# A change to a kernel

A Trainium2 kernel in raw Bass. Each change is traced through the code before it is run; then its result is given, and at the end why.

## The inputs

From the reference program:

~~~python
D_MODEL = 1024
BATCH = 1
SEQ = 256
DEPTH = 2
DEC_BATCH = 8
DEC_SEQ = 4
PAST_LEN = 2048
PAGE_SIZE = 128
N_GDN_HEADS = 4
GDN_HEAD_DIM = 128
GDN_WIDTH = N_GDN_HEADS * GDN_HEAD_DIM
GDN_CONV_WIDTH = 4
GDN_CHUNK = 64
CONF_WIDTH = D_MODEL - GDN_WIDTH
CONF_GROUPS = 4
CONF_KERNEL = 31
D_FF_DENSE = 2816
N_EXPERTS = 8
TOP_K = 2
D_FF_EXPERT = 3584
MOE_BLOCK = 128
N_DENSE_LAYERS = (DEPTH + 1) // 2
N_MOE_LAYERS = DEPTH // 2
N_MOD = 6
RMS_EPS = 1e-6
LN_EPS = 1e-5
QKV_WIDTH = 3 * GDN_WIDTH
IN_WIDTH = QKV_WIDTH + GDN_WIDTH + 2 * N_GDN_HEADS + 2 * CONF_WIDTH
kernel_name = "hybrid_gdn_conformer_adaln_moe_step"
~~~

The reference program's inputs, by name, type and shape:

~~~text
x_prompt: float32 [1, 256, 1024]
x_sample: float32 [8, 4, 1024]
c_prompt: float32 [1, 1024]
c_sample: float32 [8, 1024]
state_gdn: float32 [2, 8, 4, 128, 128]
state_gdn_conv: float32 [2, 8, 3, 1536]
state_conf_conv: float32 [2, 8, 30, 512]
w_ada: float32 [2, 1024, 6144]
b_ada: float32 [2, 6144]
g_norm1: float32 [2, 1024]
g_norm2: float32 [2, 1024]
w_in: float32 [2, 1024, 3080]
w_gdn_conv: float32 [2, 4, 1536]
a_log: float32 [2, 4]
dt_bias: float32 [2, 4]
g_gdn_out: float32 [2, 128]
w_conf_dw: float32 [2, 31, 512]
b_conf_dw: float32 [2, 512]
g_conf_ln: float32 [2, 512]
b_conf_ln: float32 [2, 512]
w_out: float32 [2, 1024, 1024]
w_ff_gate: float32 [1, 1024, 2816]
w_ff_up: float32 [1, 1024, 2816]
w_ff_down: float32 [1, 2816, 1024]
w_router: float32 [1, 1024, 8]
b_router: float32 [1, 8]
w_exp_gate: float32 [1, 8, 1024, 3584]
w_exp_up: float32 [1, 8, 1024, 3584]
w_exp_down: float32 [1, 8, 3584, 1024]
g_final: float32 [1024]
~~~

## The kernel

This version passes the check below. Parts that the changes do not touch are left out, as marked.

~~~python
from contextlib import ExitStack
import numpy as np
import concourse.bass as bass
from concourse import mybir
F32 = mybir.dt.float32
F32R = mybir.dt.float32r
I32 = mybir.dt.int32
ACT = mybir.ActivationFunctionType
ALU = mybir.AluOpType
AX = mybir.AxisListType
P = 128
D = 1024
KD = D // P
DEPTH = 2
TP, NB, TD = 256, 8, 4
TS = NB * TD
T = TP + TS
NC_ = 1 + NB
H = 4
QKV_T = 3 * H
CW = 4
CK = 31
CT = 4
MODS = 6
FT = 2816 // P
NE = 8
FC = 3584 // 512
# ... lines 28 to 33 left out
NRAW, NSPLIT, LEAD = 6, 3, 2
N_ADA, N_IN, N_OUT, N_UP, N_DOWN = 24, 12, 4, FT, FT * KD // 16
PER_EXPERT = FC * 6
# ... lines 37 to 44 stand in the diff
SEQUENCE = sum((ada_pair_keys(*p) for p in ADA_HEAD), [])
for _l in range(DEPTH):
    for _i in range(N_IN):
        SEQUENCE.append(("in", _l, _i))
        if _i in ADA_BEHIND[_l]:
            SEQUENCE += ada_pair_keys(*ADA_BEHIND[_l][_i])
    if _l == 0:
        SEQUENCE += [("up", 0, _i) for _i in range(LEAD)]
    SEQUENCE += [("out", _l, _i) for _i in range(N_OUT)]
    if _l == 0:
# ... lines 55 to 60 stand in the diff
STORED = [("ada", l, v) for l in range(DEPTH) for v in range(N_ADA)]
STORED += [(_kind, l, i) for l in range(DEPTH) for _kind, _n in (("in", N_IN), ("out", N_OUT)) for i in range(_n)]
STORED += [("up", 0, i) for i in range(N_UP)] + [("down", 0, i) for i in range(N_DOWN)]
STORED_AT = {key: n for n, key in enumerate(STORED)}
U_OUT = [STORED_AT["out", l, 0] for l in range(DEPTH)]
# ... lines 66 to 68 left out
SPLIT_UNITS = [u for u, key in enumerate(SEQUENCE) if is_split(key)]
SPLIT_AT = {u: n for n, u in enumerate(SPLIT_UNITS)}
ADA_AT = {u: n for n, u in enumerate(u for u, key in enumerate(SEQUENCE) if key[0] == "ada")}
OUT_CONF, OUT_GDN = range(2), range(2, 4)
CONF_AT = {LANDS["out", l, i]: KD * l + 4 * (i + 1) for l in range(DEPTH) for i in OUT_CONF}
OUT_AT = {LANDS["out", l, i]: N_OUT * l + 2 * (i - 1) for l in range(DEPTH) for i in OUT_GDN}
def out_unit(d, conf):
# ... lines 76 to 82 stand in the diff
def in_unit(l, i):
    return STORED_AT["in", l, i]
def ada_unit_of(l, v):
# ... lines 86 to 92 left out
IN_COLS = sum(_conf, []) + [m * P for m in range(QKV_T)] + [COL_Z + h * P for h in range(H)]
COLUMNS_IN = 316
N_CONV = QKV_T // 2
TAPS_IN = [[0, 0, 25, 8, 16, 8, 17, 13, 9, 4, 8, 5, 5, 6], [0, 0, 24, 8, 16, 13, 11, 10, 14, 3, 8, 6, 5, 6]]
SUMS_IN = {3: 0, 5: 1, 7: 2, 11: 3}
ACT_ROWS = (0, 1, 2), (4, 5)
# ... lines 99 to 104 stand in the diff
        order += [("g", c, 0), ("g", c, 1), ("u", c, 0), ("u", c, 1)]
        if c >= 1:
            order += [("d", c - 1, 0), ("d", c - 1, 1)]
# ... lines 108 to 174 left out
def later(value, it=None, per=0):
    return value if it is None else it * per + value
def program(nc, units, x_in, c_in, par_in, const_in, gdn_in, qst_in, cst_in,
            y_out, gdnp_out, gdns_out, qst_out, cst_out):
    ctx = ExitStack()
    with ctx:
# ... lines 181 to 197 left out
        mod = [keep(f"mod{l}", MODS * KD * NC_) for l in range(DEPTH)]
        gain = [keep(f"gain{i}", KD * NC_) for i in range(2 * DEPTH)]
        rstd = keep("rstd", T)
        cstat = keep("cstat", KD * P // 4)
        sg = keep("sg", 2 * T)
        ctmp = keep("ctmp", 2 * COLUMNS_IN)
        small = keep("small", 576)
        posT = keep("posT", T)
# ... lines 206 to 236 left out
        S = at("S", r0 + 78336, H * P)
# ... lines 238 to 264 left out
        ye_hi = at("ye_hi", r0 + 20480, D, F32R)
        ye_lo = at("ye_lo", r0 + 24576, D, F32R)
# ... lines 267 to 272 left out
        ps = ctx.enter_context(nc.psum_tensor("ps", [P, 8, 512], F32))
# ... lines 274 to 281 left out
        wgt, posm = (cut(small, 512 + 32 * i, 3 * NE + 1) for i in range(2))
        m1, m2, rs3, cnt, npf, npf2 = (cut(small, 352 + 8 * i, 8) for i in range(6))
        row_after = cut(small, 402, 1)
        pslot = [cut(small, 400 + i, 1) for i in range(2)]
        stmp = [cut(small, 416, 32), cut(small, 480, 32)]
        def pc(name, lo=0, n=None):
            a, b = PCOL[name]
            return par[:, a + lo:(b if n is None else a + lo + n)]
        def cc(name, rows=P, cols=None):
            a, b = CCOL[name]
            return con[0:rows, a:(b if cols is None else a + cols)]
# ... lines 293 to 302 left out
        sem = lambda name: ctx.enter_context(nc.semaphore(name))
# ... lines 304 to 306 left out
        unit_used, ada_used, out_used, in_used = sem("unit_used"), sem("ada_used"), sem("out_used"), sem("in_used")
# ... lines 308 to 313 left out
        dve_step, act_step = sem("dve_step"), sem("act_step")
        cs_ready, cstat_ready, expa_ready = sem("cs_ready"), sem("cstat_ready"), sem("expa_ready")
        row_ready, modT_ready, mod_ready = sem("row_ready"), sem("modT_ready"), sem("mod_ready")
        x_ready, sq_ready, ss_ready, rstd_ready = sem("x_ready"), sem("sq_ready"), sem("ss_ready"), sem("rstd_ready")
        hf_ready, hhi_ready, hlo_ready = sem("hf_ready"), sem("hhi_ready"), sem("hlo_ready")
        rated, hf_rows, hf_samples = sem("rated"), sem("hf_rows"), sem("hf_samples")
# ... lines 320 to 327 left out
        router_ready, parts_done = sem("router_ready"), sem("parts_done")
        WEIGHTS, LOGIT_PARTS = 1, 2
# ... lines 330 to 333 left out
        rates_done, rates_copied = sem("rates_done"), sem("rates_copied")
# ... lines 335 to 350 left out
        wq_ready, rest_ready, swq_done, swq_copied, vx_ready, sst_in, sst_done, sst_ready = (
            sem(n) for n in ("wq_ready", "rest_ready", "swq_done", "swq_copied", "vx_ready", "sst_in", "sst_done", "sst_ready"))
# ... lines 353 to 365 left out
        yhi_ready, ylo_ready, scat_done, facc_added, pass_step = (
            sem(n) for n in ("yhi_ready", "ylo_ready", "scat_done", "facc_added", "pass_step"))
        tiles = {}
        uses, done = [0] * 4, [0]
        def place(key, bank, unit=None, used=None):
# ... lines 371 to 404 left out
        for l in range(DEPTH):
            PAIRS_DONE[l, 0] = _n
            _n += len(ADA_BEHIND[l]) + (len(ADA_NORM[2]) if l else 0)
# ... lines 408 to 414 stand in the diff
        AT_AT, PM_AT, Q_AT = ((4, 0), (6, 0), (3, 0)), ((4, 0), (6, 0), (3, 128)), ((5, 0), (7, 0), (3, 256))
        block = ctx.enter_context(nc.Block())
        @block.sync
        def _(sp):
            sp.dma_start(cs[:, :], c_in).then_inc(c_loaded, 16)
            def load(u, index, it=None, per=0, first=False):
                at_ = sp.snap(index * (P * UNIT)) if it is not None else index * (P * UNIT)
                before = u - NRAW
                if not first and before in ADA_AT:
                    sp.wait_ge(ada_used, ADA_AT[before] + 1)
# ... lines 425 to 430 left out
                elif not first:
                    sp.wait_ge(lo_split, later(SPLIT_AT[before] + 1 if before < U_MOE else before - MOE_SHIFT + 1, it, per))
# ... lines 433 to 472 left out
        def _(pool):
# ... lines 474 to 483 left out
            def sample_rows(n):
                shift = mod3[n // 2][:, 3 * (n % 2)]
                for half in range(2):
                    ks = slice(4 * half, 4 * half + 4)
                    sample = lambda t: t[:, ks, TP:T].rearrange("p k (b t) -> p k b t", t=TD)
                    pool.wait_ge(rated, 2 * (n - 1) + half + 1)
                    pool.tensor_tensor(sample(hf3), sample(sq3), per_token(gain3[n][:, ks]), ALU.mult).then_inc(hf_samples, 1)
                    pool.wait_ge(hf_samples, 4 * (n - 1) + 2 * half + 1)
                    pool.tensor_tensor(sample(hf3), sample(hf3), per_token(shift[:, ks]), ALU.add).then_inc(hf_samples, 1)
            pool.wait_ge(par_loaded, 16)
            pool.wait_ge(masks_loaded, 16)
            for l in range(DEPTH):
# ... lines 496 to 535 left out
                for h in range(H):
                    pool.wait_ge(sst_ready, H * l + h + 1)
# ... lines 538 to 540 left out
            pool.wait_ge(st_out, 64 * DEPTH)
# ... lines 542 to 547 left out
            pool.memset(pt_sel[1][:, :].bitcast(F32), 0.0).then_inc(ylo_ready, 1)
            pool.wait_ge(p_out, 16 * DEPTH)
        @block.scalar
        def _(act):
            step = Steps(act, act_step)
            def split_hi(s, it=None, per=0):
                u = unit_of(s)
                act.wait_ge(raw_in[u % NRAW], later(16 * (u // NRAW + 1), it, per // NRAW * 16))
                if s >= NSPLIT:
                    act.wait_ge(unit_used, later(s - NSPLIT + 1, it, per))
                act.activation(whi[s % NSPLIT][:, :], raw[u % NRAW][:, :], ACT.Copy).then_inc(hi_split, 1)
# ... lines 559 to 563 left out
            def wait_tile(key, it=None, per=0):
                bank, use, (s, v) = tiles[key]
                act.wait_ge(s, later(v, it, per))
# ... lines 567 to 597 left out
            def round_h(n):
                for half in range(2):
                    ks = slice(4 * half, 4 * half + 4)
                    wait_hf(act, n, half)
                    act.activation(hi3[:, ks], hf3[:, ks], ACT.Copy).then_inc(hhi_ready, 1)
# ... lines 603 to 609 left out
            def project_in(l):
# ... lines 611 to 614 left out
                for i in range(N_IN):
                    if i == 3:
                        act.wait_ge(rates_done, l + 1)
                        act.activation(ctmp[:, 0:T], ps[:, 4, 0:T], ACT.Copy).then_inc(rates_copied, 1)
# ... lines 619 to 630 left out
                    if i == N_IN - 2:
                        act.wait_ge(modT_ready, PAIRS_DONE[l, 1])
# ... lines 633 to 644 left out
                    if i in CONF_UNITS:
# ... lines 646 to 650 left out
                        act.activation(sg[:, 0:T], ps[:, bank, 0:T], ACT.Sigmoid).then_inc(bank_free[bank], 1)
                    elif i < I_Z:
                        if i == I_QKV:
                            act.wait_ge(pads_in, 32 * (l + 1))
                        for s in range(2):
# ... lines 656 to 658 left out
                            act.activation(qp3[:, m, QSAMP:QPAD].rearrange("p (b s) -> p b s", s=QSEG)[:, :, CW - 1:QSEG],
                                           seqs(ps[:, bank]), ACT.Copy).then_inc(bank_free[bank], 1)
                        for s in range(2):
# ... lines 662 to 666 left out
                            act.activation(convs[m % 4][:, 0:QOUT], qp3[:, m, 0:QOUT], ACT.Copy,
                                           scale=pc(f"wq{l}", m * CW, 1)).then_inc(conv_first, 1)
# ... lines 669 to 678 left out
            def token_gates(l):
# ... lines 680 to 685 left out
                act.activation(t0, t0, ACT.Ln, bias=cc("one")).then_inc(sp_ready, 1)
# ... lines 687 to 697 left out
            def rates_sample(l):
# ... lines 699 to 702 left out
                act.activation(srs, srs, ACT.Exp, scale=-0.5).then_inc(qrs_ready, 1)
            def gate_rows(l, b, blk_i, n):
                src = gg[0:n, blk_i * H:(blk_i + 1) * H].unsqueeze(2).to_broadcast([n, H, P])
                act.activation(heads(gate_room[b], n, P), src, ACT.Copy).then_inc(gb_ready, 1)
# ... lines 707 to 718 left out
            def copy_at(l, b, blk_i, n):
                act.wait_ge(at_done, 3 * l + blk_i + 1)
                act.activation(heads(blk[b]["AT"], n, n), bank_heads(AT_AT[blk_i], n, n), ACT.Copy).then_inc(at_copied, 1)
            def copy_pm(l, b, blk_i, n, q):
                act.wait_ge(pm_done, 13 * l + q + 1)
                act.activation(heads(blk[b]["PM"], n, n), bank_heads(PM_AT[blk_i], n, n), ACT.Copy).then_inc(pm_copied, 1)
            def negate_w(l):
                act.wait_ge(w_done, l + 1)
                act.activation(heads(blk[1]["PM"], P, P), bank_heads(6, P, P), ACT.Copy, scale=-1.0).then_inc(nw_ready, 1)
            def copy_vn(l, b, n, bank):
                act.wait_ge(vn_done, 3 * l + b + 1)
                act.activation(heads(vn[b], n, P), bank_heads(bank, n, P), ACT.Copy).then_inc(vn_ready, 1)
            def copy_o(l, b):
                act.wait_ge(o_done, 3 * l + b + 1)
                act.activation(kt(oall, H)[:, :, b * P:b * P + P], bank_heads(5, P, P), ACT.Copy).then_inc(o_copied, 1)
# ... lines 734 to 748 left out
            def mixer(l):
                for i in range(len(LEVELS)):
                    for b in range(2):
                        copy_pm(l, b, b, P, 2 * i + b)
                    if i == 0:
# ... lines 754 to 760 stand in the diff
                        rates_conf(l, i // 2 - 1)
                    if i == 2:
# ... lines 763 to 767 left out
                for c in range(CT):
                    last = act.activation(kt(yc, CT)[:, c], kt(yc, CT)[:, c], ACT.Silu, bias=pc(f"bln{l}", c, 1),
                                          scale=pc(f"gln{l}", c, 1))
# ... lines 771 to 783 left out
                for s in range(2):
                    act.activation(swq[:, s * H * TS:(s + 1) * H * TS].rearrange("p (n t) -> p n t", t=TD),
                                   ps[:, 0, 0:2 * H * TS].rearrange("p (n s t) -> p n s t", s=2, t=TD)[:, :, s],
                                   ACT.Copy).then_inc(swq_copied, 1)
# ... lines 788 to 814 left out
            def up(i, it=None):
                split_hi(S_UP + i + LEAD, it, 6)
                bank, use, (s, v) = tiles[("up", i, 0)]
                act.wait_ge(s, later(v, it, 6))
                ub, uu, _ = tiles[("up", i, 1)]
                act.wait_ge(bank_free[ub], later(uu, it, 3))
                act.activation(sg[:, (i % 2) * T:(i % 2) * T + T], ps[:, bank, 0:T], ACT.Silu).then_inc(bank_free[bank], 1)
                act.wait_ge(bank_free[ub], later(uu + 1, it, 3))
                dst = act_hi[:, i * T:(i + 1) * T] if it is None else act_hi[:, bass.ds(it * (6 * T) + i * T, T)]
                act.activation(dst, ctmp[:, (i % 2) * 316:(i % 2) * 316 + T], ACT.Copy).then_inc(ahi_ready, 1)
# ... lines 825 to 839 left out
            for b in range(3):
                n = TS if b == 2 else P
                if b == 2:
                    act.wait_ge(pad_ready, DEPTH + 1)
# ... lines 844 to 849 stand in the diff
                if part < 2:
                    act.wait_ge(gx_done, g * 2 + part + 1)
                    act.activation(xe[:, part * 512:(part + 1) * 512], ps[:, bank, :], ACT.Copy).then_inc(gx_copied, 1)
# ... lines 853 to 858 stand in the diff
                for pair in range(NE // 2):
                    for q in range(2):
                        it = p_ * NE + pair * 2 + q
                        def round_hidden(c):
                            act.wait_ge(eT_done, it * FC + c + 1)
                            act.activation(at_hi[c % 2][:, :], ps[:, 4, :], ACT.Copy).then_inc(eahi_ready, 1)
# ... lines 865 to 870 stand in the diff
                                if c >= 2:
                                    act.wait_ge(eg_prod, it * FC + c - 1)
                                act.activation(sge[c % 2][:, :], ps[:, c % 2, :], ACT.Silu).then_inc(eg_gate, 1)
                                if c:
# ... lines 875 to 885 stand in the diff
            step = Steps(dve, dve_step)
            def split_lo(s, it=None, per=0):
                dve.wait_ge(hi_split, later(s + 1, it, per))
                dve.tensor_tensor(wlo[s % NSPLIT][:, :], raw[unit_of(s) % NRAW][:, :], whi[s % NSPLIT][:, :].bitcast(F32),
                                  ALU.subtract).then_inc(lo_split, 1)
# ... lines 891 to 895 left out
            def wait_tile(key, it=None, per=0):
                bank, use, (s, v) = tiles[key]
                dve.wait_ge(s, later(v, it, per))
# ... lines 899 to 905 stand in the diff
                g9 = pc(f"g{1 + second}{l}").unsqueeze(2).to_broadcast([P, KD, NC_])
                dve.scalar_tensor_tensor(gain3[2 * l + second], mod3[l][:, 1 + 3 * second], 1.0, g9, ALU.add, ALU.mult)\
                    .then_inc(mod_ready, 1)
            def rate(n, half):
                ks = slice(4 * half, 4 * half + 4)
                step(dve.tensor_tensor(sq3[:, ks], x3[:, ks], rstd[:, :].unsqueeze(1).to_broadcast([P, 4, T]), ALU.mult))
            def norm(n):
# ... lines 913 to 920 left out
                for half in range(2):
                    ks = slice(4 * half, 4 * half + 4)
# ... lines 923 to 935 left out
                    dve.tensor_tensor(sample(hf3), sample(hf3), per_token(shift[:, ks]), ALU.add).then_inc(hf_ready, 1)
                for half in range(2 if n < 3 else 0):
                    ks = slice(4 * half, 4 * half + 4)
                    dve.wait_ge(hhi_ready, 2 * n + half + 1)
                    dve.tensor_tensor(lo3[:, ks], hf3[:, ks], hi3[:, ks].bitcast(F32), ALU.subtract).then_inc(hlo_ready, 1)
            def conf_taps(l, first, end):
                for n in range(first, end):
# ... lines 943 to 953 left out
                    dve.scalar_tensor_tensor(y, cp3[:, c, j:j + TP], w, y, ALU.mult, ALU.add).then_inc(tap_prompt, 1)
            def sample_taps(l, c):
# ... lines 956 to 958 left out
                dve.tensor_scalar(y, y, pc(f"bc{l}", c, 1), None, ALU.add).then_inc(taps_summed, 1)
# ... lines 960 to 976 left out
            def project_in(l):
# ... lines 978 to 981 left out
                for i in range(N_IN):
# ... lines 983 to 995 left out
                    if i in CONF_UNITS:
# ... lines 997 to 1002 left out
                        dve.tensor_tensor(dst, seqs(ps[:, bank]), seqs(sg), ALU.mult).then_inc(bank_free[bank], 1)
# ... lines 1004 to 1031 left out
            def decay_rates(l):
# ... lines 1033 to 1037 left out
                dve.scalar_tensor_tensor(gg, t1, -1.0, pc(f"alog{l}"), ALU.mult, ALU.mult).then_inc(g_ready, 1)
# ... lines 1039 to 1065 left out
            def inverse_lower(l, b, blk_i, n):
# ... lines 1067 to 1070 left out
                dve.tensor_tensor(L, wide("ident"), L, ALU.subtract).then_inc(low_ready, 1)
            def inverse_upper(l, b, blk_i, n):
# ... lines 1073 to 1078 left out
                dve.tensor_tensor(LT, wide("ident"), LT, ALU.subtract).then_inc(linit_ready, 1)
            def inverse_level(l, b, blk_i, n, q, s, final):
# ... lines 1081 to 1090 left out
                dve.tensor_tensor(half(LT, 1), half(LT, 1), half(ps[0:n, bank, c:c + H * n], 1), ALU.subtract).then_inc(l_ready, 1)
# ... lines 1092 to 1107 left out
            def center_conf(l, t):
# ... lines 1109 to 1112 left out
                dve.scalar_tensor_tensor(y, ps[:, 0:2, 0:T], -1.0 / P, y, ALU.mult, ALU.add).then_inc(cent_ready, 1)
# ... lines 1114 to 1129 left out
            def mixer(l):
# ... lines 1131 to 1135 left out
                for i in range(len(LEVELS)):
# ... lines 1137 to 1141 left out
                    if i == 1:
# ... lines 1143 to 1147 left out
                        for s, first in enumerate((H, 0)):
# ... lines 1149 to 1152 left out
                        scale_rows(l, 0, P, ((kd[0], 2, eaf), (vb[0], 3, beta)))
                    if i == 2:
                        scale_conf(l, 0)
# ... lines 1156 to 1162 stand in the diff
                        decayed_q(l)
                products(l, 2, 2, TS)
# ... lines 1165 to 1177 left out
                for h in range(H):
                    s = heads(S, P, P)[:, h]
                    last = dve.scalar_tensor_tensor(s, s, glb1[:, h:h + 1], bank_heads(6, P, P)[:, h], ALU.mult, ALU.add)
# ... lines 1181 to 1183 left out
                dve.tensor_scalar(kd[2][:, 0:P], ps[:, 4, 0:P], row_after, None, ALU.mult).then_inc(kv_ready, 1)
                dve.wait_ge(kv_ready, 4 * l + 4)
# ... lines 1186 to 1192 stand in the diff
                dve.wait_ge(o_done, 3 * l + 3)
                dve.wait_ge(qd_ready, 2 * l + 2)
                dve.tensor_tensor(kt(oall, H)[:, :, TP:T], bank_heads(5, P, TS),
                                  swq[:, H * TS:2 * H * TS].rearrange("p (h n) -> p h n", h=H), ALU.add)\
# ... lines 1197 to 1202 left out
            def spread(l):
                dve.wait_ge(vn_ready, 3 * l + 3)
                v = ps[:, 4, 2 * P:3 * P].unsqueeze(1).to_broadcast([P, NB, P])
                dve.tensor_tensor(vx[:, :].rearrange("p (b n) -> p b n", b=NB), v,
                                  cc("seqp").unsqueeze(2).to_broadcast([P, NB, P]), ALU.mult).then_inc(vx_ready, 1)
            def new_states(l, half):
                dve.wait_ge(sst_done, 2 * l + half + 1)
                for h in range(H):
# ... lines 1211 to 1214 left out
                    if half:
                        last.then_inc(sst_ready, 1)
# ... lines 1217 to 1224 left out
            def add_gated(src, gate, d, read, done=x_ready):
# ... lines 1226 to 1231 left out
                dve.tensor_tensor(seqs(x3[:, d]), seqs(x3[:, d]), tmp, ALU.add).then_inc(done, 1)
            dve.memset(cstat[:, :], 0.0).then_inc(cs_ready, 1)
# ... lines 1234 to 1239 left out
            dve.wait_ge(ada_used, 2 * len(ADA_HEAD))
# ... lines 1241 to 1255 left out
            def up(i, it=None):
# ... lines 1257 to 1259 left out
                dve.wait_ge(bank_free[gb], later(gu + 1, it, 3))
                dve.wait_ge(s, later(v, it, 6))
# ... lines 1262 to 1264 left out
                dve.wait_ge(ahi_ready, later(i + 1, it, 6))
                cols = slice(i * T, (i + 1) * T) if it is None else bass.ds(it * (6 * T) + i * T, T)
                dve.tensor_tensor(act_lo[:, cols], tmp, act_hi[:, cols].bitcast(F32), ALU.subtract).then_inc(alo_ready, 1)
# ... lines 1268 to 1274 left out
            for i in range(N_DOWN):
                if i + LEAD < N_DOWN:
                    split_lo(S_DOWN + i + LEAD)
                while d < KD and (FT * (d + 1) - 1) // 16 == i:
                    residual(("down", d), 0, 5, d)
                    d += 1
# ... lines 1281 to 1294 stand in the diff
            step(dve.tensor_tensor(lg[:, 0:2 * NE], ps[:, 7, 0:2 * NE], pc("br", 0, 2 * NE), ALU.add))
            step(dve.tensor_tensor(lg[0:TS, 2 * NE:3 * NE], ps[0:TS, 7, 2 * NE:3 * NE], pc("br", 2 * NE, NE)[0:TS], ALU.add))
            g3 = lambda t: t.rearrange("p (b e) -> p b e", e=NE)
            one = lambda t: t[:, 0:3]
            wide = lambda t: one(t).unsqueeze(2).to_broadcast([P, 3, NE])
            step(dve.tensor_reduce(one(m1), g3(lg), AX.X, ALU.max))
            dve.tensor_tensor(g3(lg), g3(lg), wide(m1), ALU.subtract).then_inc(lsub_ready, 1)
            dve.wait_ge(lexp_ready, 1)
            step(dve.tensor_reduce(one(rs3), g3(ex), AX.X, ALU.add))
            step(dve.reciprocal(one(rs3), one(rs3)))
            step(dve.tensor_tensor(g3(ex), g3(ex), wide(rs3), ALU.mult))
            for top, hot in ((m1, o1), (m2, o2)):
                step(dve.tensor_reduce(one(top), g3(ex), AX.X, ALU.max))
                step(dve.tensor_tensor(g3(scr), g3(ex), wide(top), ALU.is_equal))
                step(dve.tensor_tensor(scr, scr, cc("rank"), ALU.mult))
# ... lines 1310 to 1316 left out
            dve.tensor_scalar(sel[:, 2 * NE:3 * NE], sel[:, 2 * NE:3 * NE], cc("valid"), None, ALU.mult).then_inc(routed, 1)
# ... lines 1318 to 1321 left out
            def token_low(b):
                n = TS if b == 2 else P
                dve.wait_ge(tok_hi_ready, b + 1)
                if b == 2:
                    dve.wait_ge(pad_ready, DEPTH + 1)
# ... lines 1327 to 1329 left out
                dve.tensor_tensor(dst.rearrange("p (a n) -> p a n", a=2),
                                  ps[0:n, 2 * b:2 * b + 2, :],
                                  tok_hi[0:n, b * D:(b + 1) * D].bitcast(F32).rearrange("p (a n) -> p a n", a=2),
                                  ALU.subtract).then_inc(tok_lo_ready, 1)
# ... lines 1334 to 1338 left out
            dve.tensor_scalar(posm, posm, -1000.0, None, ALU.add).then_inc(routed, 1)
# ... lines 1340 to 1346 left out
            dve.tensor_copy(posT[0:NE, :], ps[0:NE, 7, 0:T]).then_inc(routed, 1)
            dve.wait_ge(routed, TURNED)
            dve.wait_ge(pad_ready, DEPTH + 1)
            dve.wait_ge(ylo_ready, 1)
            def select(e):
                for b in range(3):
                    dve.tensor_scalar(pe_sel[:, b * P:(b + 1) * P], cc("iota"), posm[:, bass.ds(e + b * NE, 1)],
                                      None, ALU.is_equal)
                dve.tensor_scalar(pos_e[:, :], posT[:, :], cc("eye8")[:, bass.ds(e, 1)], None, ALU.mult)\
                    .then_inc(psel_ready, 1)
# ... lines 1357 to 1361 left out
            dve.tensor_tensor(parts[:, :, 1], wgt[:, 0:3 * NE], parts[:, :, 0].bitcast(F32), ALU.subtract).then_inc(routed, 1)
# ... lines 1363 to 1365 left out
            def gather(g, q, part, bank=7):
# ... lines 1367 to 1371 left out
                elif part == 4:
                    dve.wait_ge(gw_done, g + 1)
                    dve.tensor_reduce(pslot[q], ps[:, 7, 0:2].unsqueeze(1), AX.X, ALU.add)
                    dve.tensor_scalar(pt_sel[q][:, :], ps[:, 7, 8:8 + T], cc("ipart"), None, ALU.is_equal)\
                        .then_inc(ptsel_ready, 1)
            def add_output(at_, d, first):
                dve.wait_ge(scat_done, at_ + d + 1)
                if first:
# ... lines 1380 to 1386 stand in the diff
                    for q in range(2):
                        it = p_ * NE + pair * 2 + q
                        g = p_ * NE + pair * 2 + (q + 1)
                        def rest_hidden(c):
                            dve.wait_ge(eahi_ready, it * FC + c + 1)
                            dve.tensor_tensor(at_lo[c % 2][:, :], ps[:, 4, :], at_hi[c % 2][:, :].bitcast(F32), ALU.subtract)\
                                .then_inc(ealo_ready, 1)
# ... lines 1394 to 1400 stand in the diff
                                dve.wait_ge(eg_gate, it * FC + c + 1)
                                dve.wait_ge(unit_used, later(S_MOE + k + 1, it, PER_EXPERT))
                                dve.tensor_tensor(ae[c % 2][:, :], ps[:, 2 + c % 2, :], sge[c % 2][:, :], ALU.mult)\
                                    .then_inc(eg_prod, 1)
                            if k - 1 in SCATTER_AT:
                                add_output(it * KD, SCATTER_AT.index(k - 1), pair * 2 + q == 0)
                            if pair * 2 + q == NE - 1 and k in GATED_AT:
                                d = GATED_AT.index(k)
                                dve.wait_ge(facc_added, it * KD + KD)
                                add_gated(f3[:, d], mod3[1][:, 5], d, None, moe_added)
                            if k == GATHER_AT[0] - 1 and pair * 2 + q + 1 < NE:
# ... lines 1412 to 1427 stand in the diff
                ks = slice(4 * half, 4 * half + 4)
                sample = lambda t: t[:, ks, TP:T].rearrange("p k (b t) -> p k b t", t=TD)
                tmp = ctmp[:, 4 * TS * half:4 * TS * (half + 1)].rearrange("p (k b t) -> p k b t", k=4, t=TD)
                dve.wait_ge(scat_done, end + 4 * (half + 1))
                step(dve.tensor_tensor(tmp, sample(ps), per_token(mod3[1][:, 5, ks]), ALU.mult))
                step(dve.tensor_tensor(sample(x3), sample(x3), tmp, ALU.add))
                for d in range(4 * half, 4 * half + 4):
                    dve.scalar_tensor_tensor(x3[:, d, 0:TP], ps[:, d, 0:TP], mod3[1][:, 5, d, 0:1], x3[:, d, 0:TP],
                                             ALU.mult, ALU.add).then_inc(x_ready, 1)
# ... lines 1437 to 1439 left out
            for half in range(2):
                ks = slice(4 * half, 4 * half + 4)
# ... lines 1442 to 1444 left out
        def _(pe):
# ... lines 1446 to 1455 left out
            def ada_pair(l, m, bank, halves=range(2)):
                cst3 = cstat[:, :].rearrange("p (k c) -> p k c", k=KD)
                for half in halves:
# ... lines 1459 to 1463 left out
                    last.then_inc(ada_used, 1)
            def ada_columns(l, m, place):
# ... lines 1466 to 1470 left out
                last.then_inc(modT_ready, 1)
            def ada_run(pairs, banks, place):
                for n, pair_ in enumerate(pairs):
                    ada_pair(*pair_, banks[n % 2])
                    if n:
                        ada_columns(*pairs[n - 1], place)
                ada_columns(*pairs[-1], place)
# ... lines 1478 to 1490 left out
            def pair(phase, i, u, it=None):
                pe.wait_ge(lo_split, later(u + 1, it, 6))
                for s in range(2):
                    bank, use, _ = tiles[(phase, i, s)]
                    if use:
                        pe.wait_ge(bank_free[bank], later(use, it, 3))
# ... lines 1497 to 1500 left out
                    last.then_inc(unit_used if s else tile_done, 1)
# ... lines 1502 to 1728 left out
            def token_rates(l):
# ... lines 1730 to 1735 left out
                last.then_inc(rates_done, 1)
# ... lines 1737 to 1743 left out
            def project_tile(l, i, s):
# ... lines 1745 to 1762 left out
                last.then_inc(tile_done if s == 0 else unit_used if u in SPLIT_AT else in_used, 1)
# ... lines 1764 to 1803 left out
            pe.wait_ge(sst_ready, H)
# ... lines 1805 to 1812 left out
            for n in range(FT * KD):
# ... lines 1814 to 1824 left out
                if n % 16 == 15:
                    last.then_inc(unit_used, 1)
                elif f == FT - 1:
                    last.then_inc(tile_done, 1)
            norm(2)
            ada_run(ADA_NORM[2], ADA_NORM_ROWS[2], 2)
            project_in(1)
# ... lines 1832 to 1837 stand in the diff
            for half in range(2):
                wait_hf(pe, 3, half)
# ... lines 1840 to 1843 left out
            def token_part(b, ks):
                n = TS if b == 2 else P
                for k in ks:
                    last = pe.transpose(ps[0:n, 2 * b + k // 4, (k % 4) * P:(k % 4 + 1) * P], hf3[:, k, b * P:b * P + n],
                                        cc("ident"))
                return last
            token_part(0, range(4))
# ... lines 1851 to 1857 stand in the diff
                token_part(b, range(KD)).then_inc(tokT_done, 1)
            pe.wait_ge(routed, CHOSEN)
            s8 = lambda b: sel[:, NE * b:NE * b + NE]
            ahead = lambda a, n: s8(a).unsqueeze(1).to_broadcast([P, n, NE])
            pos = lambda a, n: ps[:, 6, NE * a:NE * (a + n)]
            for b in range(3):
                mm(pos(3, 1), cc("ones"), s8(b), start=(b == 0), stop=(b == 2))
            mm(pos(0, 3), cc("before"), sel[:, 0:3 * NE], start=True, stop=False)
            mm(pos(1, 2).rearrange("p (b e) -> p b e", e=NE), cc("ones"), ahead(0, 2), start=False, stop=False)
            mm(pos(2, 1), cc("ones"), s8(1), start=False, stop=True).then_inc(pos_done, 1)
# ... lines 1868 to 1874 left out
            def gather(g, e, part, bank=7, first=False):
                if part == 0:
                    if first:
                        pe.wait_ge(tok_hi_ready, 3)
                        pe.wait_ge(pad_ready, DEPTH + 1)
# ... lines 1880 to 1903 left out
            def scatter(d, q, bank):
                w = slice(d * P, (d + 1) * P)
                mm(ps[:, bank, 0:T], ye_hi[:, w], pt_sel[q][:, :], start=True, stop=False)
                mm(ps[:, bank, 0:T], ye_lo[:, w], pt_sel[q][:, :], start=False, stop=True).then_inc(scat_done, 1)
            with pe.Fori(0, n_pass) as p_:
                for part in (0, 1, 4, 2, 3):
                    gather(p_ * NE, 0, part, part if part < 4 else 7, True)
                for pair in range(NE // 2):
                    for q in range(2):
# ... lines 1913 to 1920 left out
                        for k, (kind, c, half) in enumerate(expert_units()):
# ... lines 1922 to 1926 left out
                            pe.wait_ge(lo_split, later(u + 1, it, PER_EXPERT))
# ... lines 1928 to 1941 left out
                            last.then_inc(unit_used, 1)
                            if k in SCATTER_AT:
                                d = SCATTER_AT.index(k)
                                if d:
                                    pe.wait_ge(facc_added, it * KD + d)
                                else:
                                    pe.wait_ge(ylo_ready, it * 2 + 1)
                                    pe.wait_ge(ptsel_ready, g)
                                scatter(d, 1 - q, 7)
                            if k in GATHER_AT and pair * 2 + q + 1 < NE:
                                if k == GATHER_AT[0]:
                                    pe.wait_ge(facc_added, it * KD + KD)
# ... lines 1954 to 1956 left out
            for d in range(KD):
                if d % 4 == 0:
                    pe.wait_ge(ylo_ready, pe.snap(n_pass * (2 * NE) + d // 4))
                if d == 7:
                    pe.wait_ge(facc_added, pe.snap(n_pass * (NE * KD)))
                scatter(d, 1, d)
            norm(4)
def pack_units(w_ada, w_in, w_out, w_gate, w_up, w_down, e_gate, e_up, e_down):
# ... lines 1965 to 1976 left out
    pair = np.stack([w_gate[0].reshape(D, FT, P), w_up[0].reshape(D, FT, P)], 2).reshape(D, 2 * FT * P)
# ... lines 1978 to 2057 left out
~~~

## The check

Each version is built for the chip and then run in the instruction-level simulator with its race detector on. The run must end, and the outputs must be finite and agree with the reference within bounds. A version can fail by a data race, a semaphore race, a deadlock, NaN or inf, wrong values, a read of memory that it has not written, or a refusal by the build. The simulator fills memory that was never written with NaN and refuses most reads of bytes that still belong to an earlier tile.

## Change 1, to the kernel above

~~~diff
--- before.py
+++ after.py
@@ -37,8 +37,8 @@
 M_ADA = N_ADA // 2
 M_FIRST = 2 * KD // 4
 ADA_HEAD = [(0, m) for m in range(M_FIRST)]
-ADA_BEHIND = [dict(enumerate([(0, m) for m in range(M_FIRST, M_ADA)], 1)), dict(enumerate([(1, m) for m in range(8, M_ADA)], 2))]
-ADA_NORM = {1: [(1, m) for m in range(M_FIRST)], 2: [(1, m) for m in range(M_FIRST, 8)]}
+ADA_BEHIND = [dict(enumerate([(0, m) for m in range(M_FIRST, M_ADA)], 1)), dict(enumerate([(1, m) for m in range(6, 10)], 2))]
+ADA_NORM = {1: [(1, m) for m in range(M_FIRST)], 2: [(1, m) for m in range(M_FIRST, 6)], 3: [(1, m) for m in range(10, M_ADA)]}
 SPLIT_IN = [range(1, 8), range(1, 7)]
 def ada_pair_keys(l, m):
     return [("ada", l, 2 * m + half) for half in range(2)]
@@ -55,6 +55,7 @@
         SEQUENCE += sum((ada_pair_keys(*p) for p in ADA_NORM[1]), [])
         SEQUENCE += [("up", 0, _i) for _i in range(LEAD, N_UP)] + [("down", 0, _i) for _i in range(N_DOWN)]
         SEQUENCE += sum((ada_pair_keys(*p) for p in ADA_NORM[2]), [])
+SEQUENCE += sum((ada_pair_keys(*p) for p in ADA_NORM[3]), [])
 LANDS = {key: u for u, key in enumerate(SEQUENCE)}
 U_MOE = len(SEQUENCE)
 N_UNITS = U_MOE + NE * PER_EXPERT
@@ -76,7 +77,6 @@
     return (OUT_CONF if conf else OUT_GDN)[d // 4]
 IN_AT = {u: n for n, u in enumerate(u for u, key in enumerate(SEQUENCE) if key[0] == "in" and not is_split(key))}
 S_UP, S_DOWN, S_MOE = SPLIT_AT[LANDS["up", 0, 0]], SPLIT_AT[LANDS["down", 0, 0]], len(SPLIT_UNITS)
-S_AFTER = [S_UP, S_MOE]
 MOE_SHIFT = U_MOE - S_MOE
 def unit_of(s):
     return SPLIT_UNITS[s] if s < S_MOE else s + MOE_SHIFT
@@ -99,6 +99,7 @@
 SCATTER_AT = range(1, 17, 2)
 GATED_AT = range(18, 34, 2)
 GATHER_AT = (18, 21, 24, 27, 30)
+NEXT_PASS_AT = 36
 def expert_units():
     order = []
     for c in range(FC):
@@ -408,7 +409,7 @@
             PAIRS_DONE[l, 1] = _n
             _n += len(ADA_NORM[1])
         NORM_BANK = [0, 0, 4, 0, 0]
-        ADA_NORM_ROWS = {1: (4, 5), 2: (5, 6)}
+        ADA_NORM_ROWS = {1: (4, 5), 2: (5, 6), 3: (4, 5)}
         uses_at = {l: [tiles[(("in", l), N_IN - 2 + b // 2, b % 2)][1] + 1 for b in range(4)] for l in range(DEPTH)}
         unit_11 = [IN_AT[LANDS["in", l, N_IN - 1]] + 1 for l in range(DEPTH)]
         R_AT, KK_AT, KQ_AT = ((4, 0), (6, 0), (2, 0)), ((5, 0), (7, 0), (2, 128)), ((0, 0), (1, 0), (2, 256))
@@ -754,7 +755,8 @@
                         rates_sample(l)
                     if i in (1, 3):
                         square_conf(l, i // 2)
-                        split_hi(S_AFTER[l] + i // 2)
+                        if l == 0:
+                            split_hi(S_UP + i // 2)
                     if i == 2:
                         act.wait_ge(tap_prompt, CT * CK * (l + 1))
                     if i in (2, 4):
@@ -844,6 +846,8 @@
                 act.wait_ge(tokT_done, b + 1)
                 act.activation(tok_hi[0:n, b * D:(b + 1) * D].rearrange("p (a n) -> p a n", a=2),
                                ps[0:n, 2 * b:2 * b + 2, :], ACT.Copy).then_inc(tok_hi_ready, 1)
+            for i in range(LEAD):
+                split_hi(S_MOE + i)
             act.wait_ge(npass_ready, 1)
             n_pass = act.value_load(npass_i[0:1, 0:1], min_val=1, max_val=3)
             def gather(g, q, part, bank=7):
@@ -853,6 +857,12 @@
                 elif part < 4:
                     act.wait_ge(gt_done, g * 2 + part - 1)
                     act.activation(ht_hi[q][:, (part - 2) * 512:(part - 1) * 512], ps[:, bank, :], ACT.Copy).then_inc(hthi_ready, 1)
+            def output_high(it, q, a):
+                if a == 0:
+                    act.wait_ge(scat_done, it * KD + KD)
+                act.wait_ge(unit_used, later(S_MOE + PER_EXPERT - 1 + a, it, PER_EXPERT))
+                act.activation(ye_hi[:, a * 512:(a + 1) * 512], ps[:, 5 + a, :], ACT.Copy, scale=pslot[q])\
+                    .then_inc(yhi_ready, 1)
             with act.Fori(0, n_pass) as p_:
                 for part in range(4):
                     gather(p_ * NE, 0, part, part)
@@ -865,6 +875,8 @@
                         for k, (kind, c, half) in enumerate(expert_units()):
                             if (kind, c, half) == ("d", FC - 2, 1):
                                 round_hidden(FC - 1)
+                            if pair * 2 + q == NE - 1 and k == PER_EXPERT - 1:
+                                output_high(it, q, 0)
                             split_hi(S_MOE + k + LEAD, it, PER_EXPERT)
                             if kind == "g" and half:
                                 act.wait_ge(unit_used, later(S_MOE + k + 1, it, PER_EXPERT))
@@ -875,11 +887,9 @@
                                     round_hidden(c - 1)
                             if k - 1 in GATHER_AT and pair * 2 + q + 1 < NE:
                                 gather(p_ * NE + pair * 2 + (q + 1), 1 - q, GATHER_AT.index(k - 1))
-                        act.wait_ge(scat_done, it * KD + KD)
-                        act.wait_ge(unit_used, later(S_MOE + PER_EXPERT, it, PER_EXPERT))
-                        for a in range(2):
-                            act.activation(ye_hi[:, a * 512:(a + 1) * 512], ps[:, 5 + a, :], ACT.Copy, scale=pslot[q])\
-                                .then_inc(yhi_ready, 1)
+                        if pair * 2 + q < NE - 1:
+                            output_high(it, q, 0)
+                        output_high(it, q, 1)
             norm(4)
         @block.vector
         def _(dve):
@@ -899,7 +909,7 @@
                 return bank
             def modulation(l, second):
                 dve.wait_ge(modT_ready, PAIRS_DONE[l, second])
-                ks = slice(2 * KD, MODS * KD) if second else slice(0, 2 * KD)
+                ks = slice(2 * KD, (MODS - l) * KD) if second else slice(0, 2 * KD)
                 bias = pc(f"b_ada{l}")[:, ks].unsqueeze(2).to_broadcast([P, ks.stop - ks.start, NC_])
                 step(dve.tensor_tensor(mod[l][:, :].rearrange("p (k c) -> p k c", c=NC_)[:, ks],
                                        ps[:, 7, 0:MODS * KD * NC_].rearrange("p (k c) -> p k c", c=NC_)[:, ks], bias, ALU.add))
@@ -1156,7 +1166,8 @@
                         center_conf(l, 1)
                         scale_rows(l, 1, P, ((kbeg[1], 2, bEG), (kd[1], 2, eaf), (vb[1], 3, beta)))
                     if i == 3:
-                        split_lo(S_AFTER[l])
+                        if l == 0:
+                            split_lo(S_UP)
                     if i == 4:
                         scale_conf(l, 1)
                         differences(l, 2, 2, TS)
@@ -1186,7 +1197,8 @@
                 dve.tensor_tensor(vb[2][0:TS, :], vb[2][0:TS, :], kbeg[2][0:TS, :], ALU.subtract).then_inc(rest_ready, 1)
                 add_conf(l, 2)
                 gate_out(l, 0, P)
-                split_lo(S_AFTER[l] + 1)
+                if l == 0:
+                    split_lo(S_UP + 1)
                 add_conf(l, 3)
                 gate_out(l, 1, P)
                 add_conf(l, 4)
@@ -1281,14 +1293,20 @@
             norm(2)
             project_in(1)
             mixer(1)
+            dve.wait_ge(rates_done, DEPTH)
+            dve.wait_ge(ada_used, len(ADA_AT) - 2 * len(ADA_NORM[3]))
+            dve.tensor_copy(cstat[:, :].rearrange("p (k c) -> p k c", k=KD)[:, :, 16:16 + NE],
+                            pc("wr").rearrange("p (k e) -> p k e", k=KD)).then_inc(router_ready, 1)
             project_out(1)
-            dve.wait_ge(ada_used, len(ADA_AT))
-            dve.tensor_copy(cstat[:, :].rearrange("p (k c) -> p k c", k=KD)[:, :, 0:NE],
-                            pc("wr").rearrange("p (k e) -> p k e", k=KD)).then_inc(router_ready, 1)
             norm(3)
             step(dve.memset(lg, 0.0))
             step(dve.memset(small[:, 512:576], 0.0))
             step(dve.memset(posT[:, :], 0.0))
+            dve.wait_ge(modT_ready, len(ADA_AT) // 2)
+            ks = slice(5 * KD, MODS * KD)
+            bias = pc("b_ada1")[:, ks].unsqueeze(2).to_broadcast([P, KD, NC_])
+            step(dve.tensor_tensor(mod[1][:, :].rearrange("p (k c) -> p k c", c=NC_)[:, ks],
+                                   ps[:, 7, 0:MODS * KD * NC_].rearrange("p (k c) -> p k c", c=NC_)[:, ks], bias, ALU.add))
             dve.wait_ge(parts_done, 1)
             dve.tensor_copy(sg[:, 0:T], ps[:, 7, 0:T]).then_inc(router_ready, 1)
             dve.wait_ge(lg_done, 1)
@@ -1380,7 +1398,21 @@
                     dve.tensor_copy(f3[:, d], ps[:, 7, 0:T]).then_inc(facc_added, 1)
                 else:
                     dve.tensor_tensor(f3[:, d], ps[:, 7, 0:T], f3[:, d], ALU.add).then_inc(facc_added, 1)
+            def output_low(it, q, a):
+                if a == 0:
+                    dve.wait_ge(facc_added, it * KD + KD)
+                dve.wait_ge(yhi_ready, it * 2 + a + 1)
+                dve.scalar_tensor_tensor(ye_lo[:, a * 512:(a + 1) * 512], ps[:, 5 + a, :], pslot[q],
+                                         ye_hi[:, a * 512:(a + 1) * 512].bitcast(F32),
+                                         ALU.mult, ALU.subtract).then_inc(ylo_ready, 1)
+            def next_pass(p_):
+                dve.tensor_scalar(posm, posm, -128.0, None, ALU.add)
+                dve.tensor_scalar(posT[0:NE, :], posT[0:NE, :], -128.0, None, ALU.add).then_inc(pass_step, 1)
+                dve.wait_ge(pass_step, p_ + 1)
+                select(0)
             with dve.Fori(0, n_pass) as p_:
+                for i in range(LEAD):
+                    split_lo(S_MOE + i, p_ * NE, PER_EXPERT)
                 for part in range(5):
                     gather(p_ * NE, 0, part, part)
                 for pair in range(NE // 2):
@@ -1394,7 +1426,12 @@
                         for k, (kind, c, half) in enumerate(expert_units()):
                             if (kind, c, half) == ("d", FC - 2, 1):
                                 rest_hidden(FC - 1)
-                            split_lo(S_MOE + k + LEAD, it, PER_EXPERT)
+                            if pair * 2 + q < NE - 1 or k < PER_EXPERT - LEAD:
+                                split_lo(S_MOE + k + LEAD, it, PER_EXPERT)
+                            elif k == PER_EXPERT - 1:
+                                output_low(it, q, 0)
+                            if pair * 2 + q == NE - 1 and k == NEXT_PASS_AT:
+                                next_pass(p_)
                             if kind == "g" and half and c:
                                 rest_hidden(c - 1)
                             if kind == "u" and half:
@@ -1412,16 +1449,9 @@
                                 select(pair * 2 + (q + 1))
                             if k - 1 in GATHER_AT and pair * 2 + q + 1 < NE:
                                 gather(g, 1 - q, GATHER_AT.index(k - 1))
-                        dve.wait_ge(facc_added, it * KD + KD)
-                        for a in range(2):
-                            dve.wait_ge(yhi_ready, it * 2 + a + 1)
-                            dve.scalar_tensor_tensor(ye_lo[:, a * 512:(a + 1) * 512], ps[:, 5 + a, :], pslot[q],
-                                                     ye_hi[:, a * 512:(a + 1) * 512].bitcast(F32),
-                                                     ALU.mult, ALU.subtract).then_inc(ylo_ready, 1)
-                dve.tensor_scalar(posm, posm, -128.0, None, ALU.add)
-                dve.tensor_scalar(posT[0:NE, :], posT[0:NE, :], -128.0, None, ALU.add).then_inc(pass_step, 1)
-                dve.wait_ge(pass_step, p_ + 1)
-                select(0)
+                        if pair * 2 + q < NE - 1:
+                            output_low(it, q, 0)
+                        output_low(it, q, 1)
             end = dve.snap(n_pass * (NE * KD))
             dve.wait_ge(moe_added, dve.snap(n_pass * KD))
             for half in range(2):
@@ -1832,6 +1862,9 @@
             mixer(1)
             project_out(1)
             norm(3)
+            pe.wait_ge(sst_ready, DEPTH * H)
+            pe.wait_ge(router_ready, WEIGHTS)
+            ada_run(ADA_NORM[3], ADA_NORM_ROWS[3], 2)
             pe.wait_ge(rstd_ready, 4)
             pe.wait_ge(router_ready, WEIGHTS)
             router = cstat[:, :].rearrange("p (k c) -> p k c", k=KD)
@@ -1851,7 +1884,7 @@
             pe.wait_ge(router_ready, LOGIT_PARTS)
             for b in range(3):
                 n = TS if b == 2 else P
-                last = mm(ps[0:n, 7, NE * b:NE * b + NE], sg[:, b * P:b * P + n], cc("comb")[:, 0:NE], start=True, stop=True)
+                last = mm(ps[0:n, 7, NE * b:NE * b + NE], sg[:, b * P:b * P + n], cc("pick")[:, 0:NE], start=True, stop=True)
             last.then_inc(lg_done, 1)
             token_part(0, range(4, KD)).then_inc(tokT_done, 1)
             for b in (1, 2):
~~~

### Trace

1. Hunks in order.
 - Layer 1 ada pairs are regrouped: behind 6..9, NORM[2] 4..5, new NORM[3] 10..11, which are appended to `SEQUENCE`.
 - `S_AFTER` goes, and `NEXT_PASS_AT = 36` and rows (4, 5) for NORM[3] come in.
 - ACT: the first MoE `split_hi` moves from `mixer(1)` to after the token copies. `output_high` replaces the tail block.
 - DVE: `modulation` stops at `(MODS - l) * KD`. The MoE `split_lo` leaves `mixer(1)`. Router weights go to cstat columns 16:24, ahead of `project_out(1)`. A late add of mod rows 40..47 reads bank 7. `output_low` and `next_pass` are new, and `split_lo` runs at each pass start.
 - PE: two waits and `ada_run(ADA_NORM[3])` follow `norm(3)`. `comb` becomes `pick`.

2. Pair counts. Layer 0 has 4 + 8 = 12 pairs. Layer 1 has 4 + 2 + 4 + 2 = 12, so `len(ADA_AT)` stays 48 units. `PAIRS_DONE` runs 4, 12, 16, then 16 + 4 + 2 = 22. Pairs m = 0..9 cover mod rows 0..39 (four each), which matches `(6 - 1) * 8 = 40`. The rest, 40..47, wait for `modT_ready` 24 = 48 // 2. The counts agree.

3. Is cstat 16:24 still in use when the router weights land? cstat has 8 × 32 columns and the conditions take 9 of each 32. The copy waits `rates_done` 2, so `token_rates` has finished, and `ada_used` 48 − 4 = 44, so all earlier pairs have been read. The last two pairs follow `pe.wait_ge(router_ready, WEIGHTS)`. The copy is ordered on both sides. The bodies of `pick` and `token_rates` are left out; the wait on `rates_done` fits rate weights having stood in the same columns.

4. Who copies the ada rows of NORM[3]? The row-copy code is left out. `ADA_NORM` and `ADA_NORM_ROWS` are keyed by norm number, and key 3 is added to both. No printed line shows a missing copy.

5. Banks 4 and 5 at NORM[3]. PE has run `norm(3)`, whose squares follow the residual adds, and waits `sst_ready` 8 = DEPTH*H for the last state updates. No conflict is visible there.

6. Bank 7 after NORM[3]. DVE adds `ps[:, 7, 0:MODS * KD * NC_]` restricted to rows 40..47, that is columns 360..431 of bank 7, after `dve.wait_ge(modT_ready, len(ADA_AT) // 2)`. This comes behind `norm(3)` and three memsets. Which PE access follows in bank 7? `dve.tensor_copy(sg[:, 0:T], ps[:, 7, 0:T])` after `parts_done` shows that the router product is put into bank 7, columns 0..287, on all partitions.

7. Does PE wait for that DVE add? After `ada_run` it waits `rstd_ready` 4, `router_ready` 1 and `wait_hf(pe, 3, half)`. `rstd_ready` comes from the norm. `router_ready` 1 was raised before `project_out(1)`. The hf semaphores are raised in `norm(3)`, or by the Pool helper. Every one of them is signalled without the add, which DVE issues after `norm(3)`. The add itself only bumps `dve_step` through `step`, which no printed PE line awaits. `parts_done` orders PE before DVE's later copy, not DVE's add before PE's write. The four product lines 1840-1843 are left out but unchanged, and the earlier version had no bank 7 read at this spot for them to await.

8. By hand: PE finishes pair 11 and raises `modT_ready` to 24. When DVE marks the hf halves of norm 3, PE starts router matmuls into bank 7. DVE meanwhile goes through memset lg, memset small and memset posT, then reads bank 7. The two streams run side by side. Columns 360..431 and 0..287 are disjoint, so values survive byte-wise. The bank is the same, though, and so are the quadrants. The Trainium skill's PSUM page says a TensorE write and a VectorE read in one bank and quadrant at once raise `PSUM_COLLISION` even at disjoint columns, and the hardware does not arbitrate. Previously the only mod add of layer 1 came before the gain that feeds hf, so hf ordered it.

9. MoE: `output_high` for the last expert, at k = 41, waits `unit_used` S_MOE + 41, i.e. unit k = 40. `split_hi(S_MOE + 43)` waits S_MOE + 43 − 3 + 1, the same value. PE reaches unit 41 on the `split_lo` done at k = 39, so there is no cycle.

10. Split order: DVE skips units 42 and 43 of the last expert and does them at pass start as units 0 and 1 of `p_ * NE`. 42 is divisible by 3 and by 6, so slots agree. Pass 1 awaits `hi_split` 336 + S_MOE + 1, raised by ACT at the previous pass's k = 40. On the first pass ACT's two new `split_hi` calls precede the loop. The last pass leaves two lo splits undone; no printed line needs them.

11. `next_pass` at k = 36: the last expert starts no gather, and gathers for it ended at k = 31 of the previous expert, so `posm`, `posT`, `pe_sel` and `pos_e` are free. The early `psel_ready` lets PE gather into banks 0..3 after unit 41. Units 40 and 41 consume at_hi and at_lo of c = 6, so bank 0..3 readers are finished. Banks 5 and 6, still being read by `output_low`, are not gather banks. `pslot[0]` is rewritten, while the last expert uses `pslot[1]`.

12. `output_low`: `facc_added` and `yhi_ready` it*2 + a + 1 are kept. DVE reads bank 5 while PE may write bank 6: different banks.

13. Weighing: counts, splits and pass overlap hold on the printed lines. The unordered bank 7 read beside the router product is the one open access. A detector that works by banks reports it; one that compares only bytes would let the version through. The forecast is a PSUM bank race.

Verdict before the run: it fails with a data race (chance of passing: 36 in 100).

### Result

The version failed with a data race.

~~~text
PsumBankConflict: PSUM bank conflict (core 0): DVE READ(ps) and the earlier PE WRITE(ps) both use PSUM bank 7, partitions 0-31, and nothing orders them: the earlier instruction is PE instruction #3523 and engine DVE is only synchronized with PE instructions through #3518.
Prior Instruction I-12347 :  PE Matmult wait:S[hf_samples]>=12 out=[dt.float32@ps_set+3584:[[4096, 32], [1, 288]]] in=[dt.float32@hf_79_set+1152:[[2304, 128], [1, 288]], dt.float32@cstat_71_set+128:[[256, 128], [1, 32]]] start_tensor_calc=False stop_tensor_calc=True tile_size=(128, 32) tile_position=(0, 0) 
Current Instruction I-6366 : DVE TensorTensor wait:S[modT_ready]>=24 out=[dt.float32@mod1_65_set+360:[[432, 128], [1, 72]]] in=[dt.float32@ps_set+3944:[[4096, 128], [1, 72]], dt.float32@par_62_set+377:[[770, 128], [1, 8], [0, 9]]] op=AluOpType.add  update:S[dve_step]++1
~~~

## Trying a fix

Steps 7 and 8 found it: the DVE add of columns 360..431 (`ps_set+3944`, `modT_ready` 24) meets PE #3523, a router matmul at `ps_set+3584`; DVE is ordered only through #3518. PE must await the add before bank 7; `router_ready` already runs from DVE to PE.

~~~diff
--- before.py
+++ after.py
@@ -328,5 +328,5 @@
         low_ready = sem("low_ready")
         router_ready, parts_done = sem("router_ready"), sem("parts_done")
-        WEIGHTS, LOGIT_PARTS = 1, 2
+        WEIGHTS, MOD_READ, LOGIT_PARTS = 1, 2, 3
         routed = sem("routed")
         CHOSEN, PLACED, TURNED, WEIGHED = 1, 2, 3, 4
@@ -1306,6 +1306,8 @@
             ks = slice(5 * KD, MODS * KD)
             bias = pc("b_ada1")[:, ks].unsqueeze(2).to_broadcast([P, KD, NC_])
-            step(dve.tensor_tensor(mod[1][:, :].rearrange("p (k c) -> p k c", c=NC_)[:, ks],
-                                   ps[:, 7, 0:MODS * KD * NC_].rearrange("p (k c) -> p k c", c=NC_)[:, ks], bias, ALU.add))
+            dve.tensor_tensor(mod[1][:, :].rearrange("p (k c) -> p k c", c=NC_)[:, ks],
+                              ps[:, 7, 0:MODS * KD * NC_].rearrange("p (k c) -> p k c", c=NC_)[:, ks], bias, ALU.add)\
+                .then_inc(router_ready, 1)
+            dve.wait_ge(router_ready, MOD_READ)
             dve.wait_ge(parts_done, 1)
             dve.tensor_copy(sg[:, 0:T], ps[:, 7, 0:T]).then_inc(router_ready, 1)
@@ -1867,5 +1869,5 @@
             ada_run(ADA_NORM[3], ADA_NORM_ROWS[3], 2)
             pe.wait_ge(rstd_ready, 4)
-            pe.wait_ge(router_ready, WEIGHTS)
+            pe.wait_ge(router_ready, MOD_READ)
             router = cstat[:, :].rearrange("p (k c) -> p k c", k=KD)
             for half in range(2):
~~~

PE now starts the router matmuls only after the add has raised `router_ready` to 2. The add needs `modT_ready` 24, which PE raises earlier in `ada_run`, so no cycle appears. The logit copy becomes count 3 and still follows `parts_done`; DVE's own wait replaces `step`. The risks are a left-out literal use of `router_ready` and a fault in the reordered expert loop, which the first run never reached. A pass is likelier than not. Chance of passing: 77 in 100.

The patched version passed the check.

The run confirms that the added `router_ready` count orders the add before the router product, and that the reordered expert loop passes in the simulator; the patched version was not run on a chip. The patch cures the fault. It gives up the overlap of the router product with the three memsets and the add. Moving the add ahead of the memsets would keep part of it; that was not tried.

## Why change 1 failed

The rule is from the Trainium skill's PSUM page: a TensorE write and a VectorE read in one bank and quadrant at once are an error even at disjoint columns, and colliding reads mostly return wrong data.

Before the change, `modulation` read these rows of bank 7 ahead of the gain that feeds the hf of norm 3, and PE's product waits for that hf.

On a chip the run would meet that error when the two overlap (not run).

The trace in hindsight. The forecast was right. Steps 6 to 8 decided it. One phrase in step 8 is false: "the only mod add of layer 1". `modulation` has two slices per layer, rows 0..15 and, before the change, 16..47. Step 8 also has DVE mark the hf halves; the wait in the message is on `hf_samples`, which Pool's `sample_rows` raises. The conclusion stands, because the product waits on hf and the moved add no longer precedes hf. Step 6's "on all partitions" is inferred; the message names partitions 0-31 for this matmul. The result settles step 13's doubt: for these two engines' accesses to PSUM the detector goes by bank and quadrant, not by bytes. Steps 3, 4, 5 and 7 rest partly on left-out lines; the patched version, which keeps those parts, settles steps 3 to 5 for the simulator, and the message settles step 7. Its pass also bears out steps 9 to 12 there, as far as the run executed those paths; nothing printed shows a second pass of the expert loop.

To carry over. When a PSUM access is moved later on one engine, check that the next access on another engine to the same bank and quadrant still waits for it, even at disjoint columns; a semaphore that used to follow the moved access may now be raised without it.
